# A change to a kernel

A Trainium2 kernel in raw Bass. Each change is traced through the code before it is run; then its result is given, and at the end why.

## The inputs

From the reference program:

~~~python
D_MODEL = 2048
BATCH = 1
SEQ = 256
DEPTH = 2
HEAD_DIM = 128
ROPE_THETA = 10000.0
NORM_EPS = 1e-6
A_HEADS = 8
A_WIDTH = A_HEADS * HEAD_DIM
DIL_CONFIGS = ((128, 1), (512, 4), (2048, 16))
B_HEADS = 4
B_VDIM = 2 * HEAD_DIM
B_WIDTH = B_HEADS * B_VDIM
Q_BLOCK = 128
C_HEADS = D_MODEL // HEAD_DIM
C_WIDTH = C_HEADS * HEAD_DIM
MOBA_BLOCK = 256
MOBA_TOPK = 3
MOBA_Q_CHUNK = 16
AB_IN = 3 * A_WIDTH + 3 * B_WIDTH + (A_WIDTH + B_WIDTH)
C_IN = 4 * C_WIDTH
N_AB = (DEPTH + 1) // 2
N_C = DEPTH // 2
DEPTH_2 = 1
GRID_W = 64
CTX_LEN = 256
EPS = 1e-6
D_SGU = D_MODEL // 4
SGU_HEADS = 4
SGU_HD = D_SGU // SGU_HEADS
SGU_CHUNK = 128
D_MLSTM = D_MODEL // 2
MLSTM_HEADS = 4
MLSTM_HD = D_MLSTM // MLSTM_HEADS
MLSTM_CHUNK = 128
QK_CONV = 3
D_POOL = D_MODEL // 4
POOL_WINDOWS = (2, 4, 8, 16)
POOL_GC = D_POOL // len(POOL_WINDOWS)
N_GATES = 2 * 2 * MLSTM_HEADS
OFF_U = 0
OFF_V = OFF_U + D_SGU
OFF_P = OFF_V + D_SGU
OFF_Q = OFF_P + D_POOL
OFF_O = OFF_Q + D_MLSTM
def setup_inputs(seed=0):
    out = dict(first_inputs(seed))
    for name, value in second_inputs(seed + 1).items():
        if name != "x":
            out[name + "_2"] = value
    return out
def setup_inputs(seed=0):
    import zlib
    import numpy as np
    out = dict(_drawn_inputs(seed))
    spreads = {}
    factors = {'norm_ab': 3.896,
     'subln_ab': 7.206,
     'norm_c': 8.0,
     'final_norm': 2.671,
     'ctx_2': 4.337,
     'c_ctx_2': 4.682,
     'ada_b_2': 2.958,
     'norm_mix_2': 4.111,
     'norm_ffn_2': 19.4,
     'sgu_norm_2': 8.0,
     'sgu_b_2': 4.645,
     'mlstm_norm_2': 41.325,
     'pool_scale_2': 3.379,
     'qk_conv_2': 3.021}
    for name, (base, spread) in spreads.items():
        noise = np.random.default_rng([zlib.crc32(name.encode()), seed]).standard_normal(out[name].shape)
        drawn = base * np.exp(spread * noise) if base else spread * noise
        out[name] = __import__('jax').numpy.asarray(drawn.astype(out[name].dtype))
    for name, factor in factors.items():
        out[name] = (out[name] * factor).astype(out[name].dtype)
    return out
~~~

## The kernel

This version passes the check below. Parts that the changes do not touch are left out, as marked.

~~~python
import math
from contextlib import ExitStack
import numpy as np
import concourse.bass as bass
from concourse import mybir
F32, F32R, BF16 = mybir.dt.float32, mybir.dt.float32r, mybir.dt.bfloat16
I32, U32 = mybir.dt.int32, mybir.dt.uint32
ALU, ACT, AX = mybir.AluOpType, mybir.ActivationFunctionType, mybir.AxisListType
P = 128
S = 256
T = S // P
D = 2048
K = D // P
# ... lines 14 to 21 left out
PRE = 4
GRID_W, WINDOWS = 64, (2, 4, 8, 16)
MH, MD = 4, 256
U_AT, V_AT, PL_AT, Q_AT, O_AT, K_AT, VM_AT, G_AT = 0, 512, 1024, 1536, 2560, 3584, 4608, 5632
PH, PK, NK = 8, 16, 128
# ... lines 27 to 35 left out
    eye = np.eye(P, dtype=np.float32)
# ... lines 37 to 50 left out
    rows, cols = S // GRID_W, GRID_W
# ... lines 52 to 61 left out
def kernel_body(nc, A, out):
    ctx = ExitStack()
    with ctx:
        BASE = 16512
        H_AT = BASE
        X_AT = H_AT + 65536
        XT_AT = X_AT + 16384
        RAW_AT = XT_AT + 32768
        WS_AT = RAW_AT + 32768
        C_AT = WS_AT + 32768
        cursor = [C_AT]
        def at(name, shape, offset, dt=F32):
            return nc.alloc_sbuf_tensor_at(name, shape, dt, offset=offset)
        def const(name, shape, dt=F32):
            t = at(name, shape, cursor[0], dt)
            size = int(np.prod(shape[1:])) * (2 if dt == BF16 else 4)
            cursor[0] += -(-size // 32) * 32
            assert cursor[0] <= 229368, (name, cursor[0])
            return t
        def sem(name):
            return ctx.enter_context(nc.semaphore(name))
# ... lines 83 to 85 left out
        xt_hi = at("xt_hi", [P, K, S], XT_AT, F32R)
        xt_lo = at("xt_lo", [P, K, S], XT_AT + 16384, F32R)
# ... lines 88 to 92 left out
        eye = const("eye_sb", [P, P])
        ones = const("ones", [P, P])
# ... lines 95 to 108 left out
        m_col = const("m_col", [P, 12, K])
        ada_bias = const("ada_bias", [P, 6, K])
        c_col = const("c_col", [P, 2, K])
        g_mix = const("g_mix", [P, K])
        g_ffn = const("g_ffn", [P, K])
        mod = const("mod", [P, 3, K])
        gate_b = const("gate_b", [P, 16])
        gates = const("gates", [P, T, 16])
# ... lines 117 to 126 left out
        xc_hi, xc_lo = (at(n, [P, K, S], H_AT + 16384 + i * 32768, F32R) for i, n in enumerate(("xc_hi", "xc_lo")))
# ... lines 128 to 132 left out
        wg_parts = const("wg_parts", [P, K, 32], F32R)
# ... lines 134 to 138 left out
        m_from = const("m_from", [MH, 2, 2])
        m_to = const("m_to", [MH, 2, 2])
        decay_x = const("decay_x", [MH, 4, MH])
        col = const("col", [P, 64])
# ... lines 143 to 148 stand in the diff
        k_t = at("k_t", [P, 8, S], XT_AT + 8192)
# ... lines 150 to 156 stand in the diff
        from_state = [at(f"from_state{i}", [P, MD + 1], WS_AT + 10368 + i * 1056) for i in range(2)]
# ... lines 158 to 164 stand in the diff
        sgu_w = at("sgu_w_sb", [P, 4, P], XT_AT)
        pool_w = at("pool_w_sb", [P, 4, P], XT_AT + 4096)
        pool_g = at("pool_g", [P, 512], XT_AT + 6144)
# ... lines 168 to 174 stand in the diff
        diag = at("diag", [P, T, P], rot_at)
        junk = at("junk", [P, T, N], WS_AT + 28672)
        parts = at("parts", [P, T, 3, D], H_AT + 40960, BF16)
        rest = at("rest", [P, 2, 512], RAW_AT + 24576)
# ... lines 179 to 195 stand in the diff
        gate_f = at("gate_f", [P, T, PH * PK], RAW_AT + 29696)
        gate_s = at("gate_s", [P, 32], RAW_AT + 30720)
        count16 = at("count16_sb", [P, 16], RAW_AT + 30848)
        keys = at("keys", [P, 2, NK], RAW_AT + 31744)
# ... lines 200 to 225 left out
        bank = ctx.enter_context(nc.psum_tensor("bank", [P, 8, 512], F32))
        x_landed = [sem(f"x_landed{i}") for i in range(4)]
        eye_landed, c_landed, const_landed, aux_landed = (sem(n) for n in ("eye_landed", "c_landed", "const_landed", "aux_landed"))
# ... lines 229 to 233 left out
        hi_ready = sem("hi_ready")
        chunk_multiplied = sem("chunk_multiplied")
        ada_landed = [sem(f"ada_landed{i}") for i in range(2)]
        ada_used = sem("ada_used")
        evacuated = sem("evacuated")
        norm_step, act_step = sem("norm_step"), sem("act_step")
        blocks_turned, hi_written, lo_written = sem("blocks_turned"), sem("hi_written"), sem("lo_written")
        second_ready = sem("second_ready")
        roped, qk_turned, qk_copied, scored, shifted = sem("roped"), sem("qk_turned"), sem("qk_copied"), sem("scored"), sem("shifted")
        exped, weighed, p_turned, p_copied, mixed, mix_taken = (sem(n) for n in ("exped", "weighed", "p_turned", "p_copied", "mixed", "mix_taken"))
# ... lines 244 to 256 stand in the diff
        block = ctx.enter_context(nc.Block())
# ... lines 258 to 265 left out
            plan[name] = dict(n=n, c0=chunks, t0=tiles, **{"from": first})
# ... lines 267 to 277 left out
        def wide(ap, shape):
            return ap.broadcast_to(shape)
# ... lines 280 to 287 left out
                tile(n, lambda n: bass.ds(n * N + g.get("from", 0), N))
# ... lines 289 to 508 left out
        def modulate(dve, i, v, k, to, last=True):
# ... lines 510 to 524 left out
        COLUMNS = ("z", "q", "k", "v")
# ... lines 526 to 920 left out
        def lam_pe(pe):
            pe.wait_ge(aux_ready, 1)
            pe.matmul(bank[:, 7, 0:2], ones[:, :], lam[:, 0:2], start=True, stop=True).then_inc(aux_summed, 1)
# ... lines 924 to 926 left out
        def lam_dve(dve):
            dve.wait_ge(aux_summed, 2)
            dve.tensor_tensor(lam[:, 3:4], lam[:, 1:2], lam[:, 0:1], ALU.subtract)
# ... lines 930 to 944 stand in the diff
            for c in range(4):
                last = pe.matmul(bank[:, 4 + c, :], ones[:, :], acc[i][:, c * 512:(c + 1) * 512], start=True, stop=True)
            last.then_inc(row_multiplied, 1)
        def take_row_act(act, i):
            act.wait_ge(row_multiplied, i + 1)
            act.activation(m_row[i][:, :].rearrange("p (c n) -> p c n", c=4), bank[:, 4:8, :], ACT.Copy).then_inc(row_taken, 1)
# ... lines 951 to 959 left out
        def block_high_act(act, v, g, scale, shift, high):
# ... lines 961 to 963 left out
            for j in range(4):
                k = g % GQ * 4 + j
                act.activation(xg[:, g % 2, j * P:(j + 1) * P], bank[:, 4 + g % 4, j * P:(j + 1) * P], ACT.Identity,
                               scale=scale[:, k:k + 1], bias=shift[:, k:k + 1])
# ... lines 968 to 1021 left out
        def ctx_block(kk, t):
            return xc_hi[:, kk, t * P:(t + 1) * P], xc_lo[:, kk, t * P:(t + 1) * P]
# ... lines 1024 to 1070 left out
        def ctx_gemm_dve(dve):
            g = plan["ctx"]
            for s in range(4 * K):
# ... lines 1074 to 1081 left out
                if s in (8, 10):
                    t = (s - 8) // 2
                    done = dve.scalar_tensor_tensor(x[:, t, :], x[:, t, :], small[:, 6 + t:7 + t], row_w[:, :], ALU.mult, ALU.mult)
                    if t:
                        done.then_inc(x_scaled, 1)
                if s == 15:
                    dve.drain()
                    square_second_dve(dve, 4, x, xn2)
                if s == 19:
# ... lines 1091 to 1096 stand in the diff
                    dve.tensor_tensor(wg_parts[:, :, 16:32], wg[:, :, :], wg_parts[:, :, 0:16].bitcast(F32), ALU.subtract).then_inc(wg_ready, 1)
                if s >= 35 and s % 4 == 3:
                    block_low_dve(dve, 3, (s - 35) // 4, xt_hi, xt_lo)
        def lat_gemm_sp(sp):
            g = plan["lat"]
            w = weights["lat"].rearrange("(q k p) n -> q p k n", k=KC, p=P)
            for n, at_ in enumerate(LAT_TILES):
                for q in range(Q):
                    c = g["c0"] + Q * n + q
                    sp.wait_ge(raw_used, KC * (c + 1))
                    sp.dma_start(raw[:, q % RAW, :, :], w[q][:, :, at_:at_ + N]).then_inc(w_landed[q % RAW], 16)
        def lat_gemm_pe(pe):
            g = plan["lat"]
            for s in range(11 * K):
# ... lines 1111 to 1113 left out
                if n == 0 and kk % 4 == 0:
                    pe.wait_ge(lo_written, PRE + NG * 3 + 4 + kk // 4 + 1)
# ... lines 1116 to 1121 stand in the diff
                if s >= 34 and s % 2 == 0 and s <= 48:
# ... lines 1123 to 1130 left out
        def lat_gemm_act(act):
            g = plan["lat"]
            for s in range(11 * K):
                n, kk = s // K, s % K
                if kk == WS:
                    if n == 0:
# ... lines 1137 to 1147 stand in the diff
                if s >= 39 and s % 2 == 1 and s <= 53:
# ... lines 1149 to 1153 left out
                if s == 104:
                    act.wait_ge(rows_cleared, 2)
                    act.dma_start(acc[3][0:1, :], A["ada_b_rows"][:, 1, :]).then_inc(bias_row_landed, 16)
# ... lines 1157 to 1168 left out
        def take_lat_act(act, n):
# ... lines 1170 to 1172 left out
            for t in range(T):
                last = act.activation(h[:, t, LAT_TILES[n]:LAT_TILES[n] + N], bank[:, 2 * (n % 2) + t, :],
                                      {O_AT: ACT.Sigmoid, O_AT + N: ACT.Sigmoid, U_AT: ACT.Gelu_apprx_tanh, V_AT: ACT.Gelu_apprx_tanh}.get(LAT_TILES[n], ACT.Copy))
            last.then_inc(evacuated, 1)
        def lat_gemm_dve(dve):
            g = plan["lat"]
# ... lines 1179 to 1187 stand in the diff
                if s == 50:
                    dve.memset(h[:, 1, 5632:5632 + 8 * (MD + 1)], 0.0)
                if s >= 41 and s % 2 == 1 and s <= 55:
                    ctx_conv_dve(dve, (s - 41) // 2)
                if s == 67:
                    dve.wait_ge(ml_a, 2)
                    dve.tensor_copy(col[:, 0:16], bank[:, 4, 0:16])
                    dve.tensor_copy(col[:, 48:64], bank[:, 4, 48:64]).then_inc(coefs_taken, 1)
# ... lines 1196 to 1203 left out
                if s == 173:
# ... lines 1205 to 1207 left out
                    dve.wait_ge(sgu_landed, 16)
# ... lines 1209 to 1212 left out
                for i in range(28):
                    if s == 72 + i * 11 // 3:
                        if i == 24:
# ... lines 1216 to 1231 stand in the diff
                pe.wait_ge(ml_row, 1)
# ... lines 1233 to 1252 left out
        def ctx_cols_pe(pe, g):
            t, half = g // 2, g % 2
# ... lines 1255 to 1258 left out
        def ctx_cols_act(act, g):
            t, half = g // 2, g % 2
# ... lines 1261 to 1293 left out
        def ctx_update_dve(dve, j):
            d, t, hh = ctx_unit(j)
            dve.wait_ge(upd_multiplied, j + 1)
            ci = j // 8
            decay = col[:, 48 + (d * 2 + ci) * 4 + hh:49 + (d * 2 + ci) * 4 + hh]
            for b in range(2):
# ... lines 1300 to 1321 stand in the diff
            for kind in range(2):
                for d in range(2):
                    for ci in range(2):
# ... lines 1325 to 1329 left out
        def ml_rows_dve(dve, u):
            rows, r_, chunk = row_views(u)
# ... lines 1332 to 1366 left out
            dve.tensor_tensor(r_("th"), r_("b"), r_("m"), ALU.add)
# ... lines 1368 to 1374 left out
            for d in range(2):
                step = -1 if d else 1
# ... lines 1377 to 1384 left out
        def ml_rows_act(act, u, part):
            rows, r_, _ = row_views(u)
# ... lines 1387 to 1391 left out
            if part == 2:
                for d in range(2):
                    step = -1 if d else 1
# ... lines 1395 to 1397 left out
                for d in range(2):
                    step = -1 if d else 1
# ... lines 1400 to 1404 left out
        def conv_pe(pe):
            pe.wait_ge(ml_row, 4)
            for i, (at_, _, _, _) in enumerate(conv_blocks()):
                if i >= 4:
                    pe.wait_ge(convolved, C0 + i - 3)
# ... lines 1410 to 1415 stand in the diff
            dve.wait_ge(conv_scaled, C0 + i + 1)
# ... lines 1417 to 1419 left out
        def conv_act(act):
            blocks = conv_blocks()
            for i in range(len(blocks) + 1):
                if i < len(blocks):
# ... lines 1424 to 1426 left out
                    act.activation(conv[i % 2][:, :], bank[:, 4 + i % 4, 0:S], ACT.Copy, scale=conv_w[:, b, 1:2]).then_inc(conv_scaled, 1)
                if i:
                    _, target, j, _ = blocks[i - 1]
                    act.wait_ge(convolved, C0 + i)
                    act.activation(target[:, j, :], conv[(i - 1) % 2][:, :], ACT.Silu).then_inc(conv_silu, 1)
        def ml_cols_pe(pe):
# ... lines 1433 to 1440 stand in the diff
            for q, n in enumerate(("wk", "wp", "i")):
# ... lines 1442 to 1445 left out
            pe.wait_ge(decays_spread, 2)
            pe.matmul(bank[:, 6, 48:64], ones[0:MH, :], decay_x[:, :, :].rearrange("h c n -> h (c n)"), start=True, stop=True).then_inc(ml_a, 1)
        def ml_cols_act(act):
# ... lines 1449 to 1474 stand in the diff
                    next(steps)
# ... lines 1476 to 1501 stand in the diff
            conv_pe(pe)
            ml_cols_pe(pe)
            pe.wait_ge(conv_silu, C0 + 16)
            pe.wait_ge(cols_taken, 8)
            pe.wait_ge(coefs_taken, 2)
# ... lines 1507 to 1532 left out
        def unit_pe(pe, ci):
            us = units(ci)
# ... lines 1535 to 1562 left out
        def unit_act(act, ci):
            us = units(ci)
# ... lines 1565 to 1582 left out
        def unit_dve(dve, ci):
            us = units(ci)
# ... lines 1585 to 1606 left out
            for j in range(9):
                if j < 8:
                    d, t, hh = us[j]
                    dve.wait_ge(ml_scored, u0 + j + 1)
# ... lines 1611 to 1623 stand in the diff
                    last = pe.matmul(bank[:, t, g * P:(g + 1) * P], sgu_w[:, g, :], h[:, t, V_AT + g * P:V_AT + (g + 1) * P], start=True, stop=True)
# ... lines 1625 to 1640 left out
        def gate_u_dve(dve):
            dve.wait_ge(mix_multiplied, 1)
# ... lines 1643 to 1649 stand in the diff
                dve.tensor_tensor(h[:, t, PL_AT:PL_AT + 512], bank[:, 2 + t, :], pool_g[:, :], ALU.mult)
# ... lines 1651 to 1814 left out
        WQ = plan["wq"]
# ... lines 1816 to 1839 left out
        def wq_act(act):
            for s in range(4 * K):
# ... lines 1842 to 1859 left out
                split_hi_act(act, WQ, s)
# ... lines 1861 to 1866 stand in the diff
                n, kk = s // K, s % K
# ... lines 1868 to 1896 left out
        def keys_score_pe(pe, n):
            if n == 0:
                pe.wait_ge(keys_landed, 32)
            for t in range(T):
                pe.wait_ge(pq_copied, T * n + t + 1)
                for j in range(4):
                    last = pe.matmul(bank[:, 4 + t, j * P:(j + 1) * P], pq_t[n % 2][:, t, j, :], keys[:, j % 2, :], start=True, stop=True)
                last.then_inc(keys_scored, 1)
        def scores(n, t):
            return key_tail[:, :, :] if (n, t) == (3, 1) else key_s[t][:, 4 * n:4 * n + 4, :]
        def copy_keys_act(act, n):
# ... lines 1908 to 1913 stand in the diff
                dve.max(best[:, 0:8], values)
                yield
            dve.drain()
            for values, left, best, where in lists:
                dve.max_index(where[:, 0:8], best[:, 0:8], values)
                yield
                dve.match_replace(left, best[:, 0:8], values, -3e38)
                yield
            dve.drain()
            for values, left, best, where in lists:
                dve.max(best[:, 8:16], left)
                yield
            dve.drain()
            for values, left, best, where in lists:
                dve.max_index(where[:, 8:16], best[:, 8:16], left)
                yield
        def key_lists(dve, n, t, js, left):
            dve.wait_ge(keys_copied, T * n + t + 1)
            return top16(dve, [(scores(n, t)[:, j, :], left[:, j, :], top_v[:, t, 4 * n + j, :], top_i[:, t, 4 * n + j, :]) for j in js])
# ... lines 1933 to 1955 stand in the diff
                dve.tensor_tensor(match[t][:, :, :], wide(best_f[:, i, :].unsqueeze(2), [P, PH * PK, 16]),
# ... lines 1957 to 1965 stand in the diff
                yield
            dve.drain()
            dve.scalar_tensor_tensor(expert_f[:, t, :], side[:, t, 0, :], float(NK), side[:, t, 1, :], ALU.mult, ALU.add)
# ... lines 1969 to 1971 left out
            dve.drain().then_inc(gate_shifted, 1)
            yield
        def gate_dve(dve, t):
# ... lines 1975 to 1981 left out
            dve.drain().then_inc(chosen, 1)
        def take_choice_dve(dve, t):
            o = slice(t * P, (t + 1) * P)
            dve.wait_ge(chosen_turned, t + 1)
# ... lines 1986 to 1989 left out
                dve.tensor_copy(side_t[i][:, o], bank[:, 6 + t, (2 + i) * P:(3 + i) * P])
# ... lines 1991 to 1998 stand in the diff
                pass
            for _ in best_pairs(dve, 0, range(6, PH)):
                pass
            for _ in name_experts(dve, 0):
                pass
            gate_dve(dve, 0)
# ... lines 2005 to 2011 stand in the diff
        def gate_exp_act(act, t):
            act.wait_ge(gate_shifted, t + 1)
            act.activation(gate_f[:, t, :], gate_f[:, t, :], ACT.Exp).then_inc(gate_exped, 1)
        def choose_turn_pe(pe, t):
            pe.wait_ge(chosen, t + 1)
# ... lines 2017 to 2025 left out
        PASSES = S // TOK
        def rows_slot(j):
            return row_ring[64 * (j % 2):64 * (j % 2) + 3, j // 2 % 2, :]
        def experts_pool(pool):
            half = PASSES // T
# ... lines 2031 to 2085 left out
        def experts_act(act):
# ... lines 2087 to 2091 left out
            def mark(m, j):
                n = TOK * m + j
                at_ = bass.ds(n, 1)
# ... lines 2095 to 2116 left out
            half = PASSES // T
# ... lines 2118 to 2132 left out
        def experts_dve(dve):
            def dot(m, j):
                n = TOK * m + j
                dve.wait_ge(u_landed[j % 4], 16 * (2 * m + j // 4 + 1))
                for hf in range(2):
                    u = u_ring[:, j % 4, hf * 1024:(hf + 1) * 1024]
                    dve.wait_ge(half_spread, 2 * PRE + 2 * n + hf + 1)
                    dve.tensor_tensor_reduce(u, u, bank[:, 2 * hf:2 * hf + 2, :].rearrange("p b n -> p (b n)"), 1.0, 0.0,
                                             ALU.mult, ALU.add, (act_in, act_half)[hf][:, j:j + 1]).then_inc(halves_read, 1)
            later = choose_later_dve(dve)
            half = PASSES // T
            for m in range(half):
# ... lines 2145 to 2150 stand in the diff
                if m == GATE_PASS:
# ... lines 2152 to 2207 left out
        def values_pe(pe):
            def four(m, first):
                for j in range(4):
                    b = 4 * m + j
                    pe.wait_ge(vw_low, PRE + b + 1)
                    for c in range(4):
                        pe.wait_ge(values_split, PRE + 4 * b + c + 1)
                        for t in range(T):
                            o = bank[:, 4 * t + c, :]
                            a_hi, a_lo = vw_hi[:, j % 2, t * P:(t + 1) * P], vw_lo[:, j % 2, t * P:(t + 1) * P]
# ... lines 2218 to 2270 left out
        def dve_program(dve):
# ... lines 2272 to 2289 left out
            dve.sem_inc(rings_free, 1)
            experts_dve(dve)
            end_of_stage(dve, "dve")
            dve.sem_inc(values_free, 1)
            values_dve(dve)
            end_of_stage(dve, "dve")
            rstd_dve(dve, 6, x)
            dve.wait_ge(aux_landed, 16 * 7)
            for t in range(T):
                dve.scalar_tensor_tensor(x[:, t, :], x[:, t, :], small[:, 6 + t:7 + t], last_w[:, :], ALU.mult, ALU.mult)
            end_of_stage(dve, "dve")
        aux_ready, aux_summed, ctx_landed, keys_landed = (sem(n) for n in ("aux_ready", "aux_summed", "ctx_landed", "keys_landed"))
        TOTAL = [0]
        @block.vector
        def _(dve):
# ... lines 2305 to 2307 left out
        def _(pe):
            pe_program(pe)
        @block.scalar
        def _(act):
            act_program(act)
        @block.gpsimd
        def _(pool):
# ... lines 2315 to 2317 left out
        def _(sp):
# ... lines 2319 to 2350 left out
def kernel(**inputs):
# ... lines 2352 to 2355 left out
    A = {k: nc.dram_tensor(f"in_{k}", v.shape, mybir.dt.from_np(v.dtype), kind="ExternalInput").ap() for k, v in arrays.items()}
# ... lines 2357 to 2360 left out
~~~

## The check

Each version is built for the chip and then run in the instruction-level simulator with its race detector on. The run must end, and the outputs must be finite and agree with the reference within bounds. A version can fail by a data race, a semaphore race, a deadlock, NaN or inf, wrong values, a read of memory that it has not written, or a refusal by the build. The simulator fills memory that was never written with NaN and refuses most reads of bytes that still belong to an earlier tile.

## Change 1, to the kernel above

~~~diff
--- before.py
+++ after.py
@@ -143,6 +143,8 @@
         sgu_b = const("sgu_b_sb", [P, 4])
         conv_c_at = cursor[0]
         conv_c = [const(f"conv_c{i}", [P, S]) for i in range(2)]
+        gates_raw = at("gates_raw", [32, S], conv_c_at)
+        both_parts = const("both_parts", [32, 16])
         assert cursor[0] <= m_row1_at - 8192
         acc = [at(f"acc{i}", [P, D], WS_AT + 16384 + i * 8192) for i in range(2)] + [at(f"acc{i + 2}", [P, D], m_row1_at - 8192 + i * 8192) for i in range(2)]
         q_t = at("q_t", [P, 8, S], XT_AT)
@@ -150,7 +152,7 @@
         rows_of = [{n: at(f"row_c_{n}", [MH, 2, S], RAW_AT + 16384 + i * 2048) for i, n in enumerate(("i", "f", "b", "m", "a_true", "nm_true", "wk", "wp"))}]
         rows_of[0]["th"] = at("row_c_th", [MH, 2, S], rot_at)
         rows = {n: at(f"row_{n}", [MH, 2, S], XT_AT + 16384 + i * 2048) for i, n in enumerate(("i", "f", "b", "m", "a_true", "nm_true", "wk", "wp"))}
-        rows["th"] = at("row_th", [MH, 2, S], WS_AT + 30720)
+        rows["th"] = at("row_th", [MH, 2, S], WS_AT + 12480)
         rows_of.append(rows)
         v_one = at("v_one", [P, T, MH, MD + 1], WS_AT)
         v_weighed = [at(f"v_weighed{i}", [P, MD + 1], WS_AT + 8256 + i * 1056) for i in range(2)]
@@ -158,7 +160,7 @@
         num = [at(f"num{i}", [P, MD + 1], WS_AT + 12480 + i * 1056) for i in range(2)]
         e_arg = [at(f"e_arg{i}", [P, P], WS_AT + 14592 + i * 512) for i in range(2)]
         p_t = [at(f"p_t{i}", [P, P], WS_AT + 15616 + i * 512) for i in range(2)]
-        conv = [at(f"conv{i}", [P, S], WS_AT + 16640 + i * 1024) for i in range(2)]
+        conv = [at(f"conv{i}", [P, S], WS_AT + 8256 + i * 1024) for i in range(2)]
         def state(d, hh, b):
             o = 5632 + (hh * 2 + b) * (MD + 1)
             return h[:, d, o:o + MD + 1]
@@ -168,7 +170,7 @@
         windows = at("windows_sb", [P, T, 4, S], XT_AT + 8192)
         pooled = [at(f"pooled{i}", [P, S], XT_AT + 8192 + i * 1024) for i in range(4)]
         sgu_g = at("sgu_g", [P, 512], rot_at)
-        mlstm_g = at("mlstm_g", [P, 1024], XT_AT + 28672)
+        mlstm_g = at("mlstm_g", [P, 1024], WS_AT + 18432)
         square_v = at("square_v", [P, 512], conv_c_at)
         square_y = [at(f"square_y{i}", [P, MD], WS_AT + 26880 + i * 1024) for i in range(2)]
         full = at("full", [P, K, S], first_const)
@@ -179,17 +181,19 @@
         hf_rows = nc.dram_tensor("hf_rows", (3, S, D), BF16, kind="Internal").ap()
         key_s = [at(f"key_s{t}", [P, 16, NK], H_AT + 8192 + t * 8192) for t in range(T)]
         key_tail = at("key_tail", [P, 4, NK], XT_AT)
+        key_late = at("key_late", [P, 4, NK], XT_AT + 24576)
         pq_t = [at(f"pq_t{i}", [P, T, 4, P], H_AT + 24576 + i * 4096) for i in range(2)]
         less = [at(f"less{t}", [P, 4, NK], o) for t, o in ((0, WS_AT + 16384), (1, XT_AT + 26624))]
-        cand = [at(f"cand{t}", [P, PH, 256], o) for t, o in ((0, WS_AT + 18432), (1, XT_AT + 2048))]
-        less2 = [at(f"less2{t}", [P, 6, 256], o) for t, o in ((0, WS_AT + 26624), (1, XT_AT + 10240))]
+        cand = [at(f"cand{t}", [P, PH, 64], o) for t, o in ((0, WS_AT + 18432), (1, XT_AT + 2048))]
+        less2 = [at(f"less2{t}", [P, PH, 64], o) for t, o in ((0, WS_AT + 26624), (1, XT_AT + 10240))]
+        code_s = [at(f"code_s{t}", [P, 2, PH * PK], o, U32) for t, o in ((0, WS_AT + 20480), (1, XT_AT + 4096))]
+        code_f = [at(f"code_f{t}", [P, 6, PH * PK], o) for t, o in ((0, WS_AT + 21504), (1, XT_AT + 5120))]
         match = [at(f"match{t}", [P, PH * PK, 16], o) for t, o in ((0, WS_AT), (1, XT_AT + 16384))]
         top_v = at("top_v", [P, T, 16, 16], RAW_AT + 16384)
         top_i = at("top_i", [P, T, 16, 16], RAW_AT + 18432, U32)
         top_f = at("top_f", [P, T, 16, 16], RAW_AT + 20480)
         best_v = at("best_v", [P, T, PH, PK], RAW_AT + 22528)
         best_i = at("best_i", [P, T, PH, PK], RAW_AT + 23552, U32)
-        best_s = at("best_s", [P, 2, PH * PK], RAW_AT + 24576, U32)
         best_f = at("best_f", [P, 2, PH * PK], RAW_AT + 25600)
         side = at("side", [P, T, 2, PH * PK], RAW_AT + 26624)
         expert_f = at("expert_f", [P, T, PH * PK], RAW_AT + 28672)
@@ -244,13 +248,13 @@
         names = """silu_done acc_summed row_taken gates_multiplied ml_a ml_row ml_exp conv_turned convolved conv_silu conv_scaled
             upd_weighed upd_multiplied upd_taken ml_weighted ml_scored ml_taken ml_mixed ml_exponent ml_exped ml_scaled
             mix_ready mix_multiplied mix_scaled mix_gelu mix_square out_root out_square full_ready part_copied part_rest part_low
-            back_turned hf_stored pq_copied pq_turned keys_copied keys_scored gate_shifted gate_exped chosen chosen_turned
-            rings_free half_spread halves_read placed one_hot weights_taken values_free indices_copied values_high values_split values_multiplied vw_high vw_low gelued wg_ready idx_ready mix_squared mix_varied mix_rooted z_weighed y_turned y_high y_low row_summed rows_cleared bias_row_landed row_multiplied x_scaled mod_ready gates_added decays_spread coefs_taken k_turned cols_taken y_ready sgu_landed"""
+            back_turned hf_stored pq_copied pq_turned keys_copied keys_kept keys_scored gate_shifted gate_exped chosen chosen_turned
+            rings_free half_spread halves_read placed one_hot weights_taken values_free indices_copied values_high values_split values_multiplied vw_high vw_low gelued wg_ready idx_ready mix_squared mix_varied mix_rooted z_weighed y_turned y_high y_low row_summed rows_cleared bias_row_landed row_multiplied x_scaled mod_ready gates_added decays_spread coefs_taken k_turned cols_taken y_ready sgu_landed gates_copied gates_turned u_gated last_cols_taken mlstm_g_landed"""
         (silu_done, acc_summed, row_taken, gates_multiplied, ml_a, ml_row, ml_exp, conv_turned, convolved, conv_silu, conv_scaled,
          upd_weighed, upd_multiplied, upd_taken, ml_weighted, ml_scored, ml_taken, ml_mixed, ml_exponent, ml_exped, ml_scaled,
          mix_ready, mix_multiplied, mix_scaled, mix_gelu, mix_square, out_root, out_square, full_ready, part_copied, part_rest, part_low,
-         back_turned, hf_stored, pq_copied, pq_turned, keys_copied, keys_scored, gate_shifted, gate_exped, chosen, chosen_turned,
-         rings_free, half_spread, halves_read, placed, one_hot, weights_taken, values_free, indices_copied, values_high, values_split, values_multiplied, vw_high, vw_low, gelued, wg_ready, idx_ready, mix_squared, mix_varied, mix_rooted, z_weighed, y_turned, y_high, y_low, row_summed, rows_cleared, bias_row_landed, row_multiplied, x_scaled, mod_ready, gates_added, decays_spread, coefs_taken, k_turned, cols_taken, y_ready, sgu_landed) = (sem(n) for n in names.split())
+         back_turned, hf_stored, pq_copied, pq_turned, keys_copied, keys_kept, keys_scored, gate_shifted, gate_exped, chosen, chosen_turned,
+         rings_free, half_spread, halves_read, placed, one_hot, weights_taken, values_free, indices_copied, values_high, values_split, values_multiplied, vw_high, vw_low, gelued, wg_ready, idx_ready, mix_squared, mix_varied, mix_rooted, z_weighed, y_turned, y_high, y_low, row_summed, rows_cleared, bias_row_landed, row_multiplied, x_scaled, mod_ready, gates_added, decays_spread, coefs_taken, k_turned, cols_taken, y_ready, sgu_landed, gates_copied, gates_turned, u_gated, last_cols_taken, mlstm_g_landed) = (sem(n) for n in names.split())
         rows_landed = [sem(f"rows_landed{i}") for i in range(4)]
         u_landed = [sem(f"u_landed{i}") for i in range(4)]
         v_landed = [sem(f"v_landed{i}") for i in range(4)]
@@ -930,15 +934,31 @@
             dve.drain()
             dve.tensor_scalar(lam[:, 2:3], lam[:, 3:4], -LAM_INIT, None, ALU.add)
         def sum_cols_pe(pe, i, v, g):
-            pe.wait_ge(ada_used, PRE + {0: 16, 1: 48, 3: 64, 4: 80}[g])
+            pe.wait_ge(ada_used, PRE + {0: 16, 1: 48}[g])
             for kk in range(K):
                 o = (v * 6 + g) * K + kk
                 last = pe.matmul(bank[:, 7 - v, o:o + 1], acc[i][:, kk * P:(kk + 1) * P], ones[:, 0:1], start=True, stop=True)
             last.then_inc(acc_summed, 1)
         def sum_cols_dve(dve, v, g):
-            dve.wait_ge(acc_summed, {(0, 0): 1, (1, 0): 2, (0, 1): 3, (1, 1): 4, (0, 3): 5, (0, 4): 6}[v, g])
+            dve.wait_ge(acc_summed, {(0, 0): 1, (1, 0): 2, (0, 1): 3, (1, 1): 4}[v, g])
             o = (v * 6 + g) * K
             dve.tensor_tensor(m_col[:, v * 6 + g, :], bank[:, 7 - v, o:o + K], ada_bias[:, g, :], ALU.add)
+        def last_cols_pe(pe, i):
+            if i == 0:
+                pe.wait_ge(ada_used, PRE + 80)
+                pe.wait_ge(u_gated, 1)
+            for c in (2 * i, 2 * i + 1):
+                kk = c % K
+                last = pe.matmul(bank[:, 0, c:c + 1], acc[c // K][:, kk * P:(kk + 1) * P], ones[:, 0:1], start=True, stop=True)
+            if i == K - 1:
+                last.then_inc(acc_summed, 1)
+        def last_cols_dve(dve):
+            dve.wait_ge(acc_summed, 5)
+            for g in (3, 4):
+                last = dve.tensor_tensor(m_col[:, g, :], bank[:, 0, (g - 3) * K:(g - 2) * K], ada_bias[:, g, :], ALU.add)
+            last.then_inc(last_cols_taken, 1)
+            dve.drain()
+            dve.scalar_tensor_tensor(mod[:, 2, :], m_col[:, 4, :], 1.0, g_ffn[:, :], ALU.add, ALU.mult)
         def sum_row_pe(pe, i):
             pe.wait_ge(bias_row_landed, 16 * (i - 1))
             pe.wait_ge(row_summed, i - 1)
@@ -1091,6 +1111,7 @@
                     root_both_dve(dve, 4)
                 if s == 26:
                     dve.memset(m_now[:, :], 0.0)
+                    dve.tensor_tensor(both_parts[:, :], eye[0:32, 0:16], eye[0:32, 16:32], ALU.add)
                     dve.tensor_copy(pick[:, :, :], wide(eye[0:MH, 0:MH].unsqueeze(2), [MH, MH, P]))
                 if s == 30:
                     dve.wait_ge(wg_ready, 1)
@@ -1116,6 +1137,8 @@
                 if s in (0, 2):
                     ctx_gates_pe(pe, s // 2)
                 if s == 6:
+                    gates_turn_pe(pe, 0)
+                if s == 9:
                     pe.wait_ge(gates_added, 1)
                     pe.wait_ge(ctx_landed, 80)
                     ml_rows_pe(pe)
@@ -1137,11 +1160,13 @@
                         take_ctx_act(act, 3)
                     else:
                         take_lat_act(act, n - 1)
-                if s == 15:
+                if s == 7:
+                    gates_act(act, 0)
+                if s == 18:
                     ml_rows_act(act, 0, 0)
-                if s == 19:
+                if s == 22:
                     ml_rows_act(act, 0, 1)
-                if s == 34:
+                if s == 37:
                     ml_rows_act(act, 0, 2)
                 if s >= 43 and s % 2 == 1 and s <= 57:
                     ctx_conv_silu_act(act, (s - 43) // 2)
@@ -1179,9 +1204,9 @@
             scans = ml_rows_dve(dve, 0)
             for s in range(11 * K):
                 split_lo_dve(dve, g, s)
-                if s == 8:
+                if s == 10:
                     gates_dve(dve, 0)
-                if s in (12, 17) or 22 <= s < 30 or s == 37:
+                if s in (15, 20) or 25 <= s < 33 or s == 40:
                     next(scans, None)
                 if s == 44:
                     dve.memset(h[:, 0, 5632:5632 + 8 * (MD + 1)], 0.0)
@@ -1216,16 +1241,25 @@
                             dve.wait_ge(bias_row_landed, 32)
                         grp, k = (3, 8 + i) if i < 8 else (4, i - 8) if i < 24 else (5, i - 24)
                         modulate(dve, 56 + i, 0, k, {3: 0, 4: 1, 5: 3}[grp])
-        def ctx_gates_pe(pe, t):
-            if t == 0:
+        def gate_blocks_pe(pe, ks, block):
+            for kk in ks:
+                a_hi, a_lo = block(kk)
+                pe.matmul(bank[0:32, 4, 0:S], wg_parts[:, kk, :], a_hi, start=kk == 0, stop=False, skip_group_check=True)
+                last = pe.matmul(bank[0:16, 4, 0:S], wg_parts[:, kk, 0:16], a_lo, start=False, stop=kk == K - 1, skip_group_check=True)
+            if ks[-1] == K - 1:
+                last.then_inc(gates_multiplied, 1)
+        def ctx_gates_pe(pe, i):
+            if i == 0:
                 pe.wait_ge(wg_ready, 2)
-            for kk in range(K):
-                a_hi, a_lo = ctx_block(kk, t)
-                o = bank[:, 4 + t, 0:32]
-                pe.matmul(o, a_hi, wg_parts[:, kk, :], start=kk == 0, stop=False, skip_group_check=True)
-                last = pe.matmul(o[:, 0:16], a_lo, wg_parts[:, kk, 0:16], start=False, stop=kk == K - 1, skip_group_check=True)
-            if t:
-                last.then_inc(gates_multiplied, 1)
+            gate_blocks_pe(pe, range(8 * i, 8 * i + 8), lambda kk: (xc_hi[:, kk, :], xc_lo[:, kk, :]))
+        def gates_act(act, u):
+            act.wait_ge(gates_multiplied, u + 1)
+            act.activation(gates_raw[:, :], bank[0:32, 4, 0:S], ACT.Copy).then_inc(gates_copied, 1)
+        def gates_turn_pe(pe, u):
+            pe.wait_ge(gates_copied, u + 1)
+            for t in range(T):
+                last = pe.matmul(bank[:, 5, t * 16:(t + 1) * 16], gates_raw[:, t * P:(t + 1) * P], both_parts[:, :], start=True, stop=True)
+            last.then_inc(gates_turned, 1)
         def ctx_conv_pe(pe, i):
             if i == 0:
                 pe.wait_ge(evacuated, PRE + plan["lat"]["t0"])
@@ -1300,22 +1334,10 @@
                 st = state(d, hh, b)
                 last = dve.scalar_tensor_tensor(st, st, decay, bank[:, 4 + 2 * (j % 2) + b, 0:MD + 1], ALU.mult, ALU.add)
             last.then_inc(upd_taken, 1)
-        def gates_pe(pe, u):
-            for t in range(T):
-                for kk in range(K):
-                    a_hi, a_lo = xt_hi[:, kk, t * P:(t + 1) * P], xt_lo[:, kk, t * P:(t + 1) * P]
-                    o = bank[:, 4 + t, 0:32]
-                    pe.matmul(o, a_hi, wg_parts[:, kk, :], start=kk == 0, stop=False, skip_group_check=True)
-                    last = pe.matmul(o[:, 0:16], a_lo, wg_parts[:, kk, 0:16], start=False, stop=kk == K - 1, skip_group_check=True)
-            last.then_inc(gates_multiplied, 1)
         def gates_dve(dve, u):
-            dve.wait_ge(gates_multiplied, u + 1)
-            for t in range(T):
-                dve.tensor_tensor(gates[:, t, :], bank[:, 4 + t, 0:16], gate_b[:, :], ALU.add)
-            dve.drain()
-            for t in range(T):
-                last = dve.tensor_tensor(gates[:, t, :], gates[:, t, :], bank[:, 4 + t, 16:32], ALU.add)
-            last.then_inc(gates_added, 1)
+            dve.wait_ge(gates_turned, u + 1)
+            dve.tensor_tensor(gates[:, :, :], bank[:, 5, 0:32].rearrange("p (t g) -> p t g", t=T), wide(gate_b[:, :].unsqueeze(1), [P, T, 16]),
+                              ALU.add).then_inc(gates_added, 1)
         def row_views(u):
             return (rows_of[u], lambda n: rows_of[u][n][:, :, :], lambda n: rows_of[u][n][:, :, :].rearrange("h d (c n) -> h d c n", c=2))
         def ml_rows_pe(pe):
@@ -1410,6 +1432,7 @@
                 for t in range(T):
                     last = pe.transpose(bank[:, 4 + i % 4, t * P:(t + 1) * P], h[:, t, at_:at_ + P], eye[:, :])
                 last.then_inc(conv_turned, 1)
+                last_cols_pe(pe, i)
         def conv_dve(dve, i):
             b = conv_blocks()[i][3]
             src, dst = bank[:, 4 + i % 4, 0:S], conv[i % 2]
@@ -1433,8 +1456,10 @@
             pe.wait_ge(conv_silu, C0 + 8)
             for g in range(4):
                 t, half = g // 2, g % 2
+                if g == 3:
+                    pe.wait_ge(last_cols_taken, 1)
                 for j in range(4):
-                    last = pe.transpose(bank[:, g, j * P:(j + 1) * P], k_t[:, half * 4 + j, t * P:(t + 1) * P], eye[:, :])
+                    last = pe.transpose(bank[:, (g + 1) % 4, j * P:(j + 1) * P], k_t[:, half * 4 + j, t * P:(t + 1) * P], eye[:, :])
                 last.then_inc(k_turned, 1)
             pe.wait_ge(convolved, C0 + 16)
             pe.wait_ge(ml_exp, 6)
@@ -1449,26 +1474,17 @@
             for g in range(4):
                 t, half = g // 2, g % 2
                 act.wait_ge(k_turned, 4 + g + 1)
-                act.activation(h[:, t, K_AT + half * 512:K_AT + half * 512 + 512], bank[:, g, :], ACT.Copy, scale=MD ** -0.5).then_inc(cols_taken, 1)
+                act.activation(h[:, t, K_AT + half * 512:K_AT + half * 512 + 512], bank[:, (g + 1) % 4, :], ACT.Copy, scale=MD ** -0.5).then_inc(cols_taken, 1)
         def ml_start_dve(dve):
             dve.wait_ge(evacuated, PRE + plan["lat"]["t0"] + 12)
             for t in range(T):
                 dve.tensor_copy(v_one[:, t, :, 0:MD], h[:, t, VM_AT:VM_AT + 1024].rearrange("p (h d) -> p h d", h=MH))
                 dve.memset(v_one[:, t, :, MD:MD + 1], 1.0)
             gates_dve(dve, 1)
-            dve.wait_ge(aux_landed, 16 * 6)
-            for t in range(T):
-                o = h[:, t, O_AT:O_AT + 1024]
-                dve.tensor_tensor(o, o, mlstm_g[:, :], ALU.mult)
-            sum_cols_dve(dve, 0, 4)
-            sum_cols_dve(dve, 0, 3)
-            dve.drain()
-            dve.scalar_tensor_tensor(mod[:, 2, :], m_col[:, 4, :], 1.0, g_ffn[:, :], ALU.add, ALU.mult)
             steps = ml_rows_dve(dve, 1)
-            next(steps)
+            for _ in range(4):
+                next(steps)
             gate_u_dve(dve)
-            for _ in range(3):
-                next(steps)
             pool_out_dve(dve)
             for i in range(16):
                 if i < 6:
@@ -1476,26 +1492,27 @@
                 conv_dve(dve, i)
             for _ in steps:
                 pass
+            last_cols_dve(dve)
             dve.wait_ge(ml_a, 4)
             dve.tensor_copy(col[:, :], bank[:, 6, 0:64]).then_inc(coefs_taken, 1)
         def ml_start_act(act):
-            act.wait_ge(gates_multiplied, 2)
+            gates_act(act, 1)
             for dst, src in ((sgu_w, "sgu_w_2"), (pool_w, "pool_w_2")):
                 act.dma_start(dst[:, :, :], A[src]).then_inc(aux_landed, 16)
             act.dma_start(windows[:, :, :, :], A["windows"]).then_inc(aux_landed, 16)
             act.dma_start(pool_g[:, :], A["pool_scale_2"].partition_broadcast(P)).then_inc(aux_landed, 16)
-            act.dma_start(mlstm_g[:, :], A["mlstm_norm_2"].partition_broadcast(P)).then_inc(aux_landed, 16)
             ml_rows_act(act, 1, 0)
             ml_rows_act(act, 1, 1)
             pooled_act(act)
             conv_act(act)
             ml_rows_act(act, 1, 2)
             ml_cols_act(act)
+            act.wait_ge(acc_summed, 5)
+            act.dma_start(mlstm_g[:, :], A["mlstm_norm_2"].partition_broadcast(P)).then_inc(mlstm_g_landed, 16)
             act.wait_ge(coefs_taken, 2)
         def ml_start_pe(pe):
-            gates_pe(pe, 1)
-            sum_cols_pe(pe, 0, 0, 3)
-            sum_cols_pe(pe, 1, 0, 4)
+            gate_blocks_pe(pe, range(K), lambda kk: (xt_hi[:, kk, :], xt_lo[:, kk, :]))
+            gates_turn_pe(pe, 1)
             pe.wait_ge(gates_added, 2)
             ml_rows_pe(pe)
             mixers_pe(pe)
@@ -1611,13 +1628,19 @@
                     dve.tensor_tensor(e_arg[j % 2][:, :], bank[:, j % 2, 0:P], order_neg[:, d, :], ALU.add).then_inc(ml_exponent, 1)
                 if j:
                     finish(j - 1)
+                if ci and j < 8:
+                    if j == 0:
+                        dve.wait_ge(mlstm_g_landed, 16)
+                    d, t, hh = us[j]
+                    o = h[:, t, O_AT + hh * MD:O_AT + (hh + 1) * MD]
+                    dve.tensor_tensor(o, o, mlstm_g[:, hh * MD:(hh + 1) * MD], ALU.mult)
                 if j < 8:
                     dve.wait_ge(ml_exped, u0 + j + 1)
                     dve.scalar_tensor_tensor(p_t[j % 2][:, :], bank[:, 2 + j % 2, 0:P], MD ** -0.5, e_arg[j % 2][:, :], ALU.mult, ALU.mult).then_inc(ml_weighted, 1)
         POOL_BANK = (2, 3, 6, 7)
         def mixers_pe(pe):
             pe.wait_ge(evacuated, PRE + plan["lat"]["t0"] + 12)
-            pe.wait_ge(aux_landed, 16 * 6)
+            pe.wait_ge(aux_landed, 16 * 5)
             pe.wait_ge(mix_ready, 1)
             for t in range(T):
                 for g in range(4):
@@ -1643,7 +1666,8 @@
             for t in range(T):
                 for g in range(4):
                     u = h[:, t, U_AT + g * P:U_AT + (g + 1) * P]
-                    dve.scalar_tensor_tensor(u, bank[:, t, g * P:(g + 1) * P], sgu_b[:, g:g + 1], u, ALU.add, ALU.mult)
+                    last = dve.scalar_tensor_tensor(u, bank[:, t, g * P:(g + 1) * P], sgu_b[:, g:g + 1], u, ALU.add, ALU.mult)
+            last.then_inc(u_gated, 1)
         def pool_out_dve(dve):
             dve.wait_ge(mix_multiplied, 3)
             for t in range(T):
@@ -1861,6 +1885,7 @@
             take_h(act, WQ, WQ["n"] - 1, (WQ["n"] - 1) % 2)
             copy_pq_act(act, WQ["n"] - 1)
             copy_keys_act(act, WQ["n"] - 1)
+            keep_keys_act(act, WQ["n"] - 2)
             take_row_act(act, 1)
         def wq_dve(dve):
             for s in range(4 * K):
@@ -1908,6 +1933,9 @@
             for t in range(T):
                 act.wait_ge(keys_scored, T * n + t + 1)
                 act.activation(scores(n, t), bank[:, 4 + t, :].rearrange("p (k n) -> p k n", k=4), ACT.Copy).then_inc(keys_copied, 1)
+        def keep_keys_act(act, n):
+            act.drain()
+            act.activation(key_late[:, :, :], scores(n, 1), ACT.Copy).then_inc(keys_kept, 1)
         def top16(dve, lists):
             dve.drain()
             for values, left, best, where in lists:
@@ -1933,23 +1961,61 @@
         def best_keys(dve, n, t, half):
             for _ in key_lists(dve, n, t, (2, 3) if half else (0, 1), less[0]):
                 pass
+        STAIRS = ((0, 0, 1, 16), (16, 1, 4, 8), (40, 4, 8, 4), (56, 8, 16, 1))
         def best_pairs(dve, t, heads):
-            for j in heads:
-                dve.tensor_tensor(cand[t][:, j, :].rearrange("p (a b) -> p a b", a=16), wide(top_v[:, t, 2 * j, :].unsqueeze(2), [P, 16, 16]),
-                                  wide(top_v[:, t, 2 * j + 1, :].unsqueeze(1), [P, 16, 16]), ALU.add)
+            lists = top_v[:, t, :, :].rearrange("p (h i) k -> p h i k", i=2)
+            hs = slice(heads[0], heads[-1] + 1)
+            n = len(heads)
+            for at_, a0, a1, nb in STAIRS:
+                na = a1 - a0
+                out = cand[t][:, hs, at_:at_ + na * nb]
+                if na == 1:
+                    dve.tensor_tensor(out, wide(lists[:, hs, 0, a0:a1], [P, n, nb]), lists[:, hs, 1, 0:nb], ALU.add)
+                elif nb == 1:
+                    dve.tensor_tensor(out, lists[:, hs, 0, a0:a1], wide(lists[:, hs, 1, 0:1], [P, n, na]), ALU.add)
+                else:
+                    dve.tensor_tensor(out.rearrange("p h (a b) -> p h a b", a=na), wide(lists[:, hs, 0, a0:a1].unsqueeze(3), [P, n, na, nb]),
+                                      wide(lists[:, hs, 1, 0:nb].unsqueeze(2), [P, n, na, nb]), ALU.add)
                 yield
             yield from top16(dve, [(cand[t][:, j, :], less2[t][:, i, :], best_v[:, t, j, :], best_i[:, t, j, :]) for i, j in enumerate(heads)])
         def name_experts(dve, t):
             dve.tensor_copy(top_f[:, t, :, :].rearrange("p j k -> p (j k)"), top_i[:, t, :, :].rearrange("p j k -> p (j k)"))
             yield
             dve.drain()
-            pairs = best_i[:, t, :, :].rearrange("p h k -> p (h k)")
-            dve.tensor_scalar(best_s[:, 0, :], pairs, 4, None, ALU.logical_shift_right)
+            spot = best_i[:, t, :, :].rearrange("p h k -> p (h k)")
+            f = code_f[t]
+            for i in range(2):
+                dve.tensor_scalar(code_s[t][:, i, :], spot, 3 - i, None, ALU.logical_shift_right)
+                yield
+            dve.tensor_copy(f[:, 0, :], spot)
             yield
-            dve.tensor_scalar(best_s[:, 1, :], pairs, 15, None, ALU.bitwise_and)
+            dve.drain()
+            dve.tensor_copy(f[:, 1:3, :].rearrange("p a n -> p (a n)"), code_s[t][:, :, :].rearrange("p a n -> p (a n)"))
             yield
             dve.drain()
-            dve.tensor_copy(best_f[:, :, :].rearrange("p a n -> p (a n)"), best_s[:, :, :].rearrange("p a n -> p (a n)"))
+            dve.tensor_scalar(f[:, 3, :], f[:, 1, :], -1.0, 0.0, ALU.add, ALU.max)
+            yield
+            dve.drain()
+            dve.scalar_tensor_tensor(f[:, 4, :], f[:, 2, :], -6.0, f[:, 3, :], ALU.add, ALU.max)
+            yield
+            dve.drain()
+            dve.scalar_tensor_tensor(best_f[:, 0, :], f[:, 0, :], -48.0, f[:, 4, :], ALU.add, ALU.max)
+            yield
+            dve.drain()
+            dve.tensor_scalar(f[:, 1, :], best_f[:, 0, :], 8.0, 8.0, ALU.mult, ALU.add)
+            yield
+            dve.tensor_scalar(f[:, 2, :], best_f[:, 0, :], 4.0, 24.0, ALU.mult, ALU.add)
+            yield
+            dve.drain()
+            dve.scalar_tensor_tensor(f[:, 3, :], best_f[:, 0, :], 16.0, f[:, 1, :], ALU.mult, ALU.min)
+            yield
+            dve.scalar_tensor_tensor(f[:, 4, :], best_f[:, 0, :], 48.0, f[:, 2, :], ALU.add, ALU.min)
+            yield
+            dve.drain()
+            dve.tensor_tensor(f[:, 5, :], f[:, 3, :], f[:, 4, :], ALU.min)
+            yield
+            dve.drain()
+            dve.tensor_tensor(best_f[:, 1, :], f[:, 0, :], f[:, 5, :], ALU.subtract)
             yield
             for i in range(2):
                 dve.drain()
@@ -1957,9 +2023,11 @@
                                   wide(count16[:, :].unsqueeze(1), [P, PH * PK, 16]), ALU.is_equal)
                 yield
                 dve.drain()
-                for j in range(PH):
-                    m = match[t][:, j * PK:(j + 1) * PK, :]
-                    dve.tensor_tensor(m, m, wide(top_f[:, t, 2 * j + i, :].unsqueeze(1), [P, PK, 16]), ALU.mult)
+                step = 1 if t else PH
+                for j in range(0, PH, step):
+                    m = match[t][:, j * PK:(j + step) * PK, :].rearrange("p (h k) a -> p h k a", k=PK)
+                    named = top_f[:, t, :, :].rearrange("p (h i) a -> p h i a", i=2)[:, j:j + step, i, :]
+                    dve.tensor_tensor(m, m, wide(named.unsqueeze(2), [P, step, PK, 16]), ALU.mult)
                     yield
                 dve.drain()
                 dve.tensor_reduce(side[:, t, i, :], match[t][:, :, :], AX.X, ALU.add)
@@ -1991,8 +2059,6 @@
             dve.drain().then_inc(idx_ready, 1)
         def choose_dve(dve):
             last = WQ["n"] - 1
-            for half in range(2):
-                best_keys(dve, last - 1, 1, half)
             for _ in best_pairs(dve, 0, range(6)):
                 pass
             for _ in key_lists(dve, last, 0, range(4), less[0]):
@@ -2005,7 +2071,10 @@
             dve.memset(three[:, :], 1.0)
             take_choice_dve(dve, 0)
         def choose_later_dve(dve):
-            yield from key_lists(dve, WQ["n"] - 1, 1, range(4), less[1])
+            last = WQ["n"] - 1
+            dve.wait_ge(keys_kept, 1)
+            yield from top16(dve, [(key_late[:, j, :], less[1][:, j, :], top_v[:, 1, 4 * (last - 1) + j, :], top_i[:, 1, 4 * (last - 1) + j, :]) for j in range(4)])
+            yield from key_lists(dve, last, 1, range(4), less[1])
             yield from best_pairs(dve, 1, range(4))
             yield from best_pairs(dve, 1, range(4, PH))
             yield from name_experts(dve, 1)
@@ -2145,6 +2214,8 @@
                 for j in range(TOK):
                     dot(m, j)
                     next(later, None)
+                    if j % 4 == 3:
+                        next(later, None)
                 if m == GATE_PASS - 1:
                     for _ in later:
                         raise AssertionError("the choice of the second half is still going on")
~~~

### Trace

1. Hunks in order.
 - gates_raw [32,256] aliases conv_c[0]; new const both_parts.
 - row "th", conv and mlstm_g move inside WS.
 - New key_late; cand and less2 shrink to 64 wide; code_s and code_f are added; best_s goes.
 - New semaphores keys_kept, gates_copied, gates_turned, u_gated, last_cols_taken, mlstm_g_landed.
 - sum_cols loses groups 3 and 4; last_cols_pe/dve take them through bank 0.
 - both_parts is written at s == 26; the lat steps of PE, ACT and DVE shift by 2 to 3.
 - Gates are computed transposed in bank 4 and turned into bank 5.
 - conv_pe calls last_cols_pe; k transposes use bank (g+1)%4.
 - ml_start drops the mlstm_g multiply, and its load moves to the end under mlstm_g_landed; unit_dve multiplies in ci 1.
 - The mixers wait goes from 16*6 to 16*5; gate_u signals u_gated.
 - keep_keys_act, STAIRS, the decode in name_experts, the grouped match multiply, and the later choice with an extra next().

2. WS bytes. v_one is 2*4*257*4 = 8224, ending below 8256. conv takes 8256..10304, inside v_weighed (8256..10368). The new "th" takes 12480..14528, inside num (12480..14592). acc[0] is 16384..24576 and acc[1] 24576..32768, and last_cols_pe reads both during conv. Does anything write them then? The old conv at 16640 and old "th" at 30720 would have; the new places do not. mlstm_g at 18432..22528 lies in acc[0], but its DMA follows `act.wait_ge(acc_summed, 5)`, and the count is 4 from sum_cols plus 1 at i == 15. Closed.

3. Gates. gate_blocks_pe with kk = 0 starts bank[0:32,4,0:256]; the lo matmul adds to partitions 0..15 of the same quadrant and columns, where the bits are set (the Trainium skill, "PSUM — Partial Sum Buffer", has first_mm clear a bank by quadrant and later matmuls add). kk = 15 ends the group. both_parts[p,g] is 1 for p = g and p = g+16, so the turn sums the hi and lo rows. K = 32 matches gates_raw's 32 partitions. ACT reads bank 4 after gates_multiplied u+1; PE writes bank 5 after gates_copied; DVE reads after gates_turned. both_parts is written at ctx s == 26, before DVE's s == 30 increment of wg_ready, which PE awaits at 2. The removed `gates_multiplied, 2` wait before the ACT loads into XT is inside gates_act(act, 1). Closed.

4. Bank 0. Can last_cols_pe collide with DVE's reads of sgu results? i = 0 waits u_gated 1, signalled by the last read of banks 0 and 1. For i = 0..15, c = 2i, 2i+1 covers 0..31: acc[0] for c below 16, acc[1] above. DVE reads columns 0..31 after acc_summed 5. k transposes g = 0,1,2 use banks 1,2,3; g = 3 uses bank 0 after last_cols_taken 1. DVE reaches that increment after conv and the row steps, which do not need k_turned g = 3 on the printed lines; ACT runs ml_rows part 2 before ml_cols_act. No cycle there.

5. Deferred multiply. In ci 1, j = 0 waits mlstm_g_landed 16. us[j] has eight units; `d, t, hh` with the chunk reversed by d would cover each (t,hh) once. At j the multiply follows finish(j-1) and precedes finish(j). The inside of finish is left out; the printed order puts each product before its unit's finish.

6. Stairs. Widths are 16, 3*8, 4*4, 8*1: 64 in all, ending at 16, 40, 56, 64. Do they hold every possible top-16 pair? A pair needs (a+1)(b+1) <= 16: a=1 allows b<8, a=4 allows b<3, a=8 allows b<1. Covered. Decode: spot 15 gives max(-33,-3,0)=0. Spot 39: 39>>3=4 gives 3, 39>>2=9 gives 3, a=3. Spot 40: 4. Spot 55: 13-6=7 and 55-48=7. Spot 63: 15. Bases: min(16a,8a+8,4a+24,a+48) gives 0, 16, 32 at a=3, 40 at a=4, 56 at a=8. Then 39-32=7, right.

7. Space for the choice. t = 0: cand 18432..20480, code_s to 21504, code_f to 24576, less2 26624..28672, disjoint. t = 1: cand 2048..4096, code_s to 5120, code_f to 8192, less2 10240..12288, match 16384..24576, key_late 24576..26624, less[1] to 28672. keep_keys_act copies scores(2,1) after a drain and the last take_h; the DVE reader waits keys_kept 1.

8. Counts of aux_landed. Old ml_start_act added sgu_w, pool_w, windows, pool_g, mlstm_g: five loads. The mixers waited for 16*6, so one load came before. The new code adds four, and the wait is 16*5, which agrees. Does every later wait on aux_landed follow? dve_program, printed and absent from the diff, still has `dve.wait_ge(aux_landed, 16 * 7)` before it reads last_w.

9. The old total after ml_start was 6 loads, 96; the final wait is 112, so exactly one more load (that of last_w) completes it. Could there have been two later loads? Then 112 could be met in the old code before last_w's own load had all landed, since the Trainium skill ("DMA: Bandwidth & Descriptors") says DMAs sharing a semaphore fill each other's counts and completion is not FIFO, and that version passed. No hunk adds a load on aux_landed. The new total is 1+4+1 = 6 loads, 96. The final wait needs 112. mlstm_g's 16 go to mlstm_g_landed. DVE stops before the last scaling and the output stage behind it never starts. The line that issues last_w is left out; the count rests on the old constants.

10. Weighing. The gates, bank 0, acc aliases and stair decode close on printed lines. The final aux_landed wait is short by 16 on every schedule. The forecast is a run that stops with the vector engine waiting on aux_landed >= 112 while it stands at 96.

Verdict before the run: it deadlocks (chance of passing: 9 in 100).

### Result

The version deadlocked.

~~~text
DeadlockException: Deadlock detected!
simulate(): machine quiescent with 7 timeline(s) still parked — deadlock:
  The program has branches, so an instruction said to be still to come may never run.
  Core 0: DVE is stuck at I-5617 (TensorScalarPtr, kernel.py:2370): aux_landed (Sem107) is 96 and must be >= 112. Everything found on this core that adds to it has run; ACT I-20142 (DMACopy, kernel.py:2339) is the last in program order.
  Core 0: PL is stuck at I-21873 (EventSemaphore): barrier_Pool_Activation_PE_DVE_SP_gather (Sem96) is 0 and must be >= 4. SP I-21870 (Drain, just after kernel.py:2399) would add 1, but comes 2 instructions after I-21857, where SP is stuck; 3 more instructions would add to it.
  Core 0: SP is stuck at I-21857 (DMACopy, kernel.py:2399): stage_done (Sem113) is 8 and must be >= 9. DVE I-5619 (Drain, just after kernel.py:2370) would add 1, but comes 2 instructions after I-5617, where DVE is stuck.
  Core 0: PE is stuck at I-21860 (UnconditionalBranch): stage_done (Sem113) is 8 and must be >= 9. DVE I-5619 (Drain, just after kernel.py:2370) would add 1, but comes 2 instructions after I-5617, where DVE is stuck.
  Core 0: ACT is stuck at I-21861 (UnconditionalBranch, just after kernel.py:367): stage_done (Sem113) is 8 and must be >= 9. DVE I-5619 (Drain, just after kernel.py:2370) would add 1, but comes 2 instructions after I-5617, where DVE is stuck.
~~~

## Trying a fix

Steps 8 and 9 of the trace found this fault. The vector engine stops at `dve.wait_ge(aux_landed, 16 * 7)` in `dve_program`: the semaphore is 96, six loads, because the 16 of `mlstm_g` now go to `mlstm_g_landed`. The repair is to lower that count to 16 * 6.

~~~diff
--- before.py
+++ after.py
@@ -2366,5 +2366,5 @@
             end_of_stage(dve, "dve")
             rstd_dve(dve, 6, x)
-            dve.wait_ge(aux_landed, 16 * 7)
+            dve.wait_ge(aux_landed, 16 * 6)
             for t in range(T):
                 dve.scalar_tensor_tensor(x[:, t, :], x[:, t, :], small[:, 6 + t:7 + t], last_w[:, :], ALU.mult, ALU.mult)
~~~

The message says that everything adding to `aux_landed` has run at 96, so a wait for 96 is met exactly when all six loads have landed, that of `last_w` included. The mixers wait already counts 16 * 5. Every other engine was parked only behind `stage_done` or the closing barrier. The risk left is a wrong value from the stair decode or the deferred multiply, since the stop came before any comparison of outputs, or a race in left-out lines. Chance of passing: 88 in 100.

The patched version passed the check.

The passing run confirms that 96 meets the last wait on `aux_landed` and that nothing behind it fails; the patched version was not run on a chip. The patch cures the fault: the wait again counts every load on its semaphore, and it gives up no overlap and no part of the change. The stair decode and the deferred multiply, named as risks, passed with it, though neither was tested alone. No other printed wait needs mending.

## Why change 1 failed

The rule is arithmetic in the code: a cumulative wait must not exceed the sum of the increments on its semaphore. Before the change `mlstm_g` was one of seven loads, which made up exactly the `16 * 7` awaited. A chip would hang too (not run), since the Trainium skill, "Debugging Trainium Hangs", names an unsatisfiable semaphore wait as a cause of kernel hangs.

The trace in hindsight. The forecast was right. Step 8 found the wait left unchanged, and step 9 decided the case. Step 9 rested on the left-out line that issues the last load, inferred from the old constants; the message settles that total. Step 5 left the inside of `finish` open, and step 4 argued from printed lines only that there is no cycle around `last_cols_taken`. The failing run had already passed those stages, parking only at the final wait, and the patched version passes the check with that code unchanged, which settles both for the simulator.

To carry over. When a change moves a load from a shared, cumulatively counted semaphore to its own, recount every later wait on the old semaphore, including those far outside the changed hunks, against the new total of increments.
